# A change to a kernel

A Trainium2 kernel in raw Bass. Each change is traced through the code before it is run; then its result is given, and at the end why.

## The inputs

From the reference program:

~~~python
D_MODEL = 1024
BATCH = 1
SEQ = 512
DEPTH = 2
N_MIXERS = 2
N_SSD_LAYERS = (DEPTH + 1) // 2
N_DSA_LAYERS = DEPTH // 2
EPS = 1e-6
SSD_EXPAND = 2
SSD_D_INNER = SSD_EXPAND * D_MODEL
SSD_HEAD_DIM = 64
SSD_HEADS = SSD_D_INNER // SSD_HEAD_DIM
SSD_GROUPS = 8
SSD_HEADS_PER_GROUP = SSD_HEADS // SSD_GROUPS
SSD_STATE = 128
SSD_CONV = 4
SSD_CHUNK = 128
SSD_GN = SSD_GROUPS * SSD_STATE
SSD_CONV_DIM = SSD_D_INNER + 2 * SSD_GN
SSD_PROJ = SSD_D_INNER + SSD_CONV_DIM + SSD_HEADS
ATT_HEADS = 16
ATT_KV_HEADS = 4
ATT_Q_PER_KV = ATT_HEADS // ATT_KV_HEADS
ATT_HEAD_DIM = 64
IDX_HEADS = 8
IDX_HEAD_DIM = 64
TOPK_MAX = 256
Q_BLOCK = 128
DSA_Q_END = ATT_HEADS * ATT_HEAD_DIM
DSA_K_END = DSA_Q_END + ATT_KV_HEADS * ATT_HEAD_DIM
DSA_V_END = DSA_K_END + ATT_KV_HEADS * ATT_HEAD_DIM
DSA_QI_END = DSA_V_END + IDX_HEADS * IDX_HEAD_DIM
DSA_KI_END = DSA_QI_END + IDX_HEAD_DIM
DSA_PROJ = DSA_KI_END + IDX_HEADS
MOE_GROUPS = 4
MOE_EXPERTS_PER_GROUP = 4
MOE_TOPK = 2
~~~

The reference program's inputs, by name, type and shape:

~~~text
x: float32 [1, 512, 1024]
c: float32 [1, 1024]
ada_w: float32 [2, 1024, 6144]
ada_b: float32 [2, 6144]
norm_mix: float32 [2, 1024]
norm_ffn: float32 [2, 1024]
ssd_w_in: float32 [1, 1024, 6176]
ssd_conv_w: float32 [1, 4, 4096]
ssd_conv_b: float32 [1, 4096]
ssd_dt_bias: float32 [1, 32]
ssd_a_log: float32 [1, 32]
ssd_d: float32 [1, 32]
ssd_norm: float32 [1, 2048]
ssd_w_out: float32 [1, 2048, 1024]
dsa_w_in: float32 [1, 1024, 2120]
dsa_q_norm: float32 [1, 64]
dsa_k_norm: float32 [1, 64]
dsa_w_out: float32 [1, 1024, 1024]
moe_w_group: float32 [2, 1024, 4]
moe_b_group: float32 [2, 4]
moe_w_expert: float32 [2, 1024, 16]
moe_b_expert: float32 [2, 16]
moe_w1: float32 [2, 16, 1024, 256]
moe_w3: float32 [2, 16, 1024, 256]
moe_w2: float32 [2, 16, 256, 1024]
~~~

## The kernel

This version passes the check below. Parts that the changes do not touch are left out, as marked.

~~~python
from contextlib import ExitStack
import numpy as np
import concourse.bass as bass
from concourse import mybir
F32 = mybir.dt.float32
I32 = mybir.dt.int32
ALU = mybir.AluOpType
ACT = mybir.ActivationFunctionType
AX = mybir.AxisListType
P = 128
D = 1024
SEQ = 512
NT = SEQ // P
KD = D // P
# ... lines 15 to 17 left out
DI = 2048
G = 8
HEADS = 32
HD = 64
# ... lines 22 to 25 left out
CT = DI // P
# ... lines 27 to 29 left out
QH, KVH = 16, 4
IH = 8
# ... lines 32 to 36 left out
NE = NG * EG
FH = 256
OVER = 2 * SEQ // (P + 1)
NB = NE + OVER
ADA_SLOT = KD * D
EXPERT_SLOT = KD * 2 * FH + 2 * D
PER_USE = {
    "n_sq": NT, "n_rs": 1, "n_xn": NT, "n_col": 1, "n_tr": KD, "n_ev0": KD // 2, "n_ev1": KD // 2,
    "pe_gate": 2, "d_gate": 2, "x_up": NT,
    "xn_stored": 16, "rt_in": 64, "pe_rt": 1, "d_g": 1, "d_e": 1, "a_r": 2, "d_m": 1, "pe_rank": 1, "d_r": 1,
    "pe_idx": 1, "d_idx": 1, "over_ids": 1,
# ... lines 48 to 54 stand in the diff
def build(nc, t):
    with ExitStack() as ctx:
# ... lines 57 to 59 left out
        def sem(name):
            name = name.split(".")[0]
            if name not in sems:
                sems[name] = ctx.enter_context(nc.semaphore(name))
            return sems[name]
        def count(name, value):
            base, _, use = name.partition(".")
            if use:
                value = value + (int(use) - (base == "x_up")) * PER_USE[base]
            return value + (base in CREDIT)
        def due(value):
            return not isinstance(value, int) or value > 0
        def chunks_before(u):
            tt, kv = max(u, 0) // 4, max(u, 0) % 4
            return 4 * (tt * (tt + 1) // 2) + kv * (tt + 1)
# ... lines 75 to 77 left out
        bank = [ctx.enter_context(nc.psum_tensor(f"bank{i}", [P, 512], F32)) for i in range(8)]
        xn_dram = [nc.dram_tensor(f"xn_rows{l}", (SEQ, D), F32, kind="Internal").ap() for l in range(2)]
        y_dram = nc.dram_tensor("slot_rows", (NB * P, D), F32, kind="Internal").ap()
# ... lines 81 to 86 left out
        after = sb("after", [P, P])
        before = sb("before", [P, P])
# ... lines 89 to 103 left out
        work = sb("work", [P, 18944])
# ... lines 105 to 123 left out
        yT = cv(CT, SEQ)
# ... lines 125 to 143 left out
        gatebc0 = zs[0].rearrange("p a b -> p (a b)")
        xbcT = [xn_flat[:, i * 2048:(i + 1) * 2048].rearrange("p (a b) -> p a b", b=SEQ) for i in range(2)]
        mv = Carve()
        xg = [mv(D) for _ in range(2)]
        xgT = [mv(KD, P) for _ in range(2)]
# ... lines 149 to 155 stand in the diff
        lg = mv(NT, NG + NE)
        gsh, cand, goh, ein, oh1, oh2, m4 = (mv(NT, 4) for _ in range(7))
        prod = mv(NT, NE)
        M1, M2, MM, rank, toff = (mv(NT, NE) for _ in range(5))
        g1, g2, g3, wc1, wc2, mx1, mx2 = (mv(NT) for _ in range(7))
        tot, over, cumi, base2 = (mv(NE) for _ in range(4))
# ... lines 162 to 169 left out
        av = Carve()
# ... lines 171 to 177 left out
        PT = av(4, 4 * P)
        o = av(D)
        oT = av(KD, P)
        kiw = o.rearrange("p (k n) -> p k n", k=KD)
        rel = [oT[:, 4 * i:4 * i + 4, :].rearrange("p a b -> p (a b)") for i in range(2)]
        wiw = av(KD, IH)
        wi = av(NT, IH)
# ... lines 185 to 191 stand in the diff
        w13 = [s[:, 0:KD * 2 * FH].rearrange("p (k f) -> p k f", k=KD) for s in slot]
        w2s = [s[:, KD * 2 * FH:].rearrange("p (k n) -> p k n", k=2) for s in slot]
        gw = [s.rearrange("p (k f) -> p k f", k=KD) for s in slot]
        wo_ssd = [wts[:, i * 4096:(i + 1) * 4096].rearrange("p (c n) -> p c n", c=4) for i in range(3)]
        ada = [ada_buf.rearrange("p (k n) -> p k n", k=KD), yT.rearrange("p c t -> p (c t)").rearrange("p (k n) -> p k n", k=KD)]
        late_sum = [zs[1].rearrange("p a b -> p (a b)"), work[:, upad_at:upad_at + D]]
# ... lines 198 to 202 left out
        ada_d = t["ada_w"].rearrange("l (p k) (j n) -> l j p k n", k=KD, j=6)
        dsa_in = t["dsa_w_in"][0].rearrange("(p k) n -> p k n", k=KD)
        def bc(ap, n):
            return ap.unsqueeze(2).broadcast_to([ap.shape[0], ap.shape[1], n])
# ... lines 207 to 215 left out
        def top_up(eng, filling, per_block):
            for b in range(NE, NB):
                with eng.If(filling < b - NE + 1):
                    for name, n in per_block:
                        eng.sem_inc(sem(name.format(par=b % 2)), n)
        block = ctx.enter_context(nc.Block())
        @block.sync
        def _(sp):
            def load_ada(i, buf, s):
                sp.dma_start(buf, ada_d[i // 6, i % 6]).then_inc(s, 16)
            def load_group(g, par):
                s = sem(f"group_w{par}")
                for dst, col, n in ((0, OFF_X, GC), (GC, OFF_B, NS), (GC + NS, OFF_C, NS), (GC + 2 * NS, OFF_Z, GC)):
# ... lines 229 to 236 stand in the diff
            load_ada(2, ada[0], sem("ada_in"))
            def ssd_loads(g, par, last):
# ... lines 239 to 242 left out
                load_ada(g + 3, ada[0], sem("ada_in"))
            for g in range(G):
                ssd_loads(g, g % 2, g >= G - 2)
                if g == 0:
                    for n in range(0, OVER * P, SEQ):
                        rows = min(SEQ, OVER * P - n)
                        sp.dma_start(y_dram[NE * P + n:NE * P + n + rows, :], t["x"][0, 0:rows, :]).then_inc(sem("rows_set"), 16)
            for c in range(3):
                if c == 0:
                    sp.wait_ge(sem("pe_z"), NT * G)
                sp.dma_start(wo_ssd[c], t["ssd_w_out"][0, c * 512:(c + 1) * 512, :].rearrange("(c p) n -> p c n", p=P)
                             ).then_inc(sem(f"wo_in{c}"), 16)
            sp.wait_ge(sem("pe_wo"), 1)
            sp.dma_start(wo_ssd[0], t["ssd_w_out"][0, 1536:2048, :].rearrange("(c p) n -> p c n", p=P)
                         ).then_inc(sem("wo_in0"), 16)
            sp.wait_ge(sem("d_late"), 1)
            load_ada(11, ada[0], sem("ada_in"))
# ... lines 260 to 267 left out
            def moe_loads(l):
# ... lines 269 to 272 left out
                with sp.Fori(0, NE // 2 - 1) as i:
                    for par in range(2):
                        sp.wait_ge(sem(f"pe_h.{l}"), count(f"pe_h.{l}", i * 2 + par + 1))
                        load_expert(l, i * 2 + par + 2, par)
                        sp.wait_ge(sem(f"pe_o.{l}"), count(f"pe_o.{l}", i * 2 + par + 1))
                        load_w2(l, i * 2 + par + 2, par)
                filling = overflow(sp, l)
                with sp.Fori(NE // 2, (NB + 1) // 2) as i:
                    for par in range(2):
                        with filled(sp, 0, filling, i * 2 + par):
                            e = sp.value_load(ovi[0:1, bass.DynSlice(i * 2 + par - NE, 1)], min_val=0, max_val=NE - 1)
                            sp.wait_ge(sem(f"pe_h.{l}"), count(f"pe_h.{l}", i * 2 + par - 1))
                            load_expert(l, e, par)
# ... lines 286 to 292 stand in the diff
                sp.dma_start(wq[i], dsa_in[:, :, OFF_Q + i * 512:OFF_Q + (i + 1) * 512]).then_inc(sem("wq_in"), 16)
            sp.wait_ge(sem("x_up.2"), count("x_up.2", NT))
            top_up(sp, filling, (("exp13_{par}", 32), ("exp2_{par}", 16)))
            sp.dma_start(wqi, dsa_in[:, :, OFF_QI:OFF_QI + 512]).then_inc(sem("wqi_in"), 16)
            for i in range(2):
                sp.dma_start(kiw[:, :, i * HD:(i + 1) * HD], dsa_in[:, :, OFF_KI:OFF_KI + HD]).then_inc(sem("wqi_in"), 16)
                sp.dma_start(qkw[i * HD:(i + 1) * HD, 0:1], t["dsa_q_norm"].rearrange("o (d a) -> d (o a)", a=1)).then_inc(sem("wqi_in"), 16)
                sp.dma_start(qkw[i * HD:(i + 1) * HD, 1:2], t["dsa_k_norm"].rearrange("o (d a) -> d (o a)", a=1)).then_inc(sem("wqi_in"), 16)
            sp.dma_start(wiw, dsa_in[:, :, OFF_WI:OFF_WI + IH]).then_inc(sem("wqi_in"), 16)
# ... lines 302 to 305 left out
            for i in range(NT):
                sp.wait_ge(sem("x_up.4"), count("x_up.4", i + 1))
# ... lines 308 to 310 left out
        def _(pool):
# ... lines 312 to 352 left out
            def step(g, j, par, last):
# ... lines 354 to 369 left out
                pool.tensor_tensor(yb, yb, zs[par][:, j], ALU.mult).then_inc(sem("p_y"), 1)
# ... lines 371 to 388 left out
            def moe(l):
# ... lines 390 to 392 left out
                filling = overflow(pool, l)
                def gather(b):
                    if due(2 * (b - 1)):
                        pool.wait_ge(sem(f"pe_t.{l}"), count(f"pe_t.{l}", 2 * (b - 1)))
                    pool.indirect_dma_start(xg[b % 2], None, xn_dram[l],
                                            bass.IndirectOffsetOnAxis(ap=idx[:, b:b + 1], axis=0)).then_inc(sem(f"gath{l}_{b % 2}"), 16)
                for b in range(NE):
                    gather(b)
                for b in range(NE, NB):
                    with pool.If(filling > b - NE):
                        gather(b)
                for i in range(2):
                    pool.wait_ge(sem(f"y_stored_{i}.{l}"), count(f"y_stored_{i}.{l}", 16 * (NE // 2)))
                for b in range(NE, NB):
# ... lines 407 to 418 stand in the diff
            for tt in range(NT):
                pool.wait_ge(sem("d_hss"), tt + 1)
                pool.tensor_scalar(hrs, hss, 1.0 / HD, EPS, ALU.mult, ALU.add)
# ... lines 422 to 425 left out
        def _(pe):
            credit(pe, [n for n in CREDIT if n[:2] == "pe"])
            def mm(out, lhsT, rhs, k, n):
                return pe.matmul(out, lhsT, rhs, start=(k == 0), stop=(k == n - 1))
# ... lines 430 to 444 left out
            def gate(i, banks):
                for k in range(KD):
                    last = pe.matmul(bank[banks[k // 4]][:, (k % 4) * P:(k % 4 + 1) * P],
                                     modcol[:, 3 * i + 2, k:k + 1].broadcast_to([P, P]), ident[:], start=True, stop=True)
                    if k % 4 == 3:
                        last.then_inc(sem(f"pe_gate.{i}"), 1)
# ... lines 451 to 455 left out
            pe.wait_ge(sem("d_first"), 1)
            ada_columns(ada[0][:, 0]).then_inc(sem("pe_ada"), 1)
            pe.wait_ge(sem("d_first"), 2)
# ... lines 459 to 547 left out
            def group(g, par, last, even):
                for j in range(NT):
                    scan_in(g, par, j)
                    if not last:
# ... lines 552 to 557 stand in the diff
                    if not last:
                        project_z(g + 1, 1 - par, j)
                pe.wait_ge(sem("d_ps"), g + 1)
                ada_columns(ada[0][:, 0]).then_inc(sem("pe_ad"), 1)
                turn_y(g, NT - 1)
            pe.wait_ge(sem("d_ada"), 2)
            with pe.Fori(0, G // 2 - 1) as i:
                group(i * 2, 0, False, i)
                group(i * 2 + 1, 1, False, i)
            group(G - 2, 0, False, G // 2 - 1)
# ... lines 568 to 584 stand in the diff
                gate(i, (2, 3))
                hT_ready(i)
                pe.wait_ge(sem(f"rt_in.{l}"), count(f"rt_in.{l}", 64))
                for tt in range(NT):
                    for k in range(KD):
                        last = mm(bank[4][:, tt * 20:(tt + 1) * 20], hT[:, k, tt * P:(tt + 1) * P], rtw[:, k], k, KD)
# ... lines 591 to 599 left out
                def turn_rows(b, par, n):
                    pe.wait_ge(sem(f"gath{l}_{par}"), count(f"gath{l}_{par}", n * 16 + 16))
                    for hh in range(2):
                        if due(b):
                            pe.wait_ge(sem(f"t_ev{hh}.{l}"), count(f"t_ev{hh}.{l}", b))
# ... lines 605 to 608 left out
                def up(b, par, n):
                    pe.wait_ge(sem(f"t_ev0.{l}"), count(f"t_ev0.{l}", b + 1))
                    pe.wait_ge(sem(f"t_ev1.{l}"), count(f"t_ev1.{l}", b + 1))
# ... lines 612 to 617 left out
                def turn_hidden(b, par):
                    pe.wait_ge(sem(f"d_hid.{l}"), count(f"d_hid.{l}", b + 1))
                    if due(b):
                        pe.wait_ge(sem(f"a_ht.{l}"), count(f"a_ht.{l}", b))
                    for k in range(2):
                        last = pe.transpose(bank[4][:, k * P:(k + 1) * P], hid[:, k:FH:2], ident[:])
                    last.then_inc(sem(f"pe_ht.{l}"), 1)
# ... lines 625 to 632 stand in the diff
                        for k in range(2):
                            last = mm(bank[6 + hh][:], hidT[:, k, :], w2s[par][:, k, hh * 512:(hh + 1) * 512], k, 2)
                    last.then_inc(sem(f"pe_o.{l}"), 1)
# ... lines 636 to 654 left out
                filling = overflow(pe, l)
# ... lines 656 to 669 left out
            pe.wait_ge(sem("x_up.1"), count("x_up.1", NT))
            pe.wait_ge(sem("d_late"), 2)
            ada_columns(late_sum[0])
            ada_columns(late_sum[1], KD).then_inc(sem("pe_ada"), 1)
            filling = moe(0)
# ... lines 675 to 680 left out
            for j in range(5):
                if due(j - 1):
                    pe.wait_ge(sem("a_qi"), j - 1)
                for k in range(KD):
                    lw = wqi[:, k, j * P:(j + 1) * P] if j < 4 else kiw[:, k, :]
                    last = mm(bank[j % 2][:], lw, hT[:, k, :], k, KD)
                last.then_inc(sem("pe_qi"), 1)
            for tt in range(NT):
                for k in range(KD):
# ... lines 690 to 711 stand in the diff
                        pe.wait_ge(sem("qk_ev"), n - 1)
# ... lines 713 to 716 left out
            for tt in range(NT):
# ... lines 718 to 722 left out
                for i in range(3):
# ... lines 724 to 731 stand in the diff
                tt, kv = u // 4, u % 4
                w = (tt + 1) * P
                for i in range(4):
                    h = 4 * kv + i
                    rows = slice((h % 2) * HD, (h % 2 + 1) * HD)
# ... lines 737 to 740 left out
            def attend(u):
                tt, kv = u // 4, u % 4
                base = chunks_before(u)
                if u % 4 == 0:
                    if due(2 * tt):
                        pe.wait_ge(sem("d_xo"), 2 * tt)
# ... lines 747 to 758 stand in the diff
                        last = mm(bank[6 + h // 8][:, (h % 8) * HD:(h % 8 + 1) * HD], PT[:, c, i * P:(i + 1) * P],
                                  V[:, c, kv * HD:(kv + 1) * HD], c, tt + 1)
                last.then_inc(sem("pe_pv"), 1)
            def project_out(tt):
                pe.wait_ge(sem("d_o"), tt + 1)
# ... lines 764 to 770 left out
                for hh in range(2):
                    for k in range(KD):
                        last = mm(bank[6 + hh][:], oT[:, k, :], wo_dsa[:, k, hh * 512:(hh + 1) * 512], k, KD)
                    last.then_inc(sem("pe_xo"), 1)
# ... lines 775 to 781 left out
            pe.wait_ge(sem("d_xo"), 8)
            moe(1)
        @block.scalar
        def _(act):
            credit(act, [n for n in CREDIT if n[0] == "a"])
            def copy(out, in_):
                return act.activation(out, in_, ACT.Copy)
            def squares(i):
                for tt in range(NT):
                    if i > 0:
                        act.wait_ge(sem("x_up"), (i - 1) * NT + tt + 1)
                    act.activation(xn[:, tt], x[:, tt], ACT.Square, accum_out=ssq[:, i, tt:tt + 1]).then_inc(sem(f"n_sq.{i}"), 1)
# ... lines 794 to 865 left out
                    act.wait_ge(sem("p_y"), count("p_y", m + 1))
# ... lines 867 to 886 left out
            def moe(l):
                i = 1 + 2 * l
                squares(i)
                act.wait_ge(sem(f"x_up.{i}"), count(f"x_up.{i}", NT))
# ... lines 891 to 903 left out
                def turned(b, par):
# ... lines 905 to 910 left out
                    act.drain().then_inc(sem(f"t_ev1.{l}"), 1)
                def gate_tanh(b, par):
# ... lines 913 to 915 left out
                    act.activation(mth, bank[2 + par][:, 0:FH], ACT.Tanh, scale=0.5).then_inc(sem(f"a_mt.{l}"), 1)
                def hidden_turned(b):
                    act.wait_ge(sem(f"pe_ht.{l}"), count(f"pe_ht.{l}", b + 1))
# ... lines 919 to 931 stand in the diff
                turned(0, 0)
                gate_tanh(0, 0)
                turned(1, 1)
# ... lines 935 to 949 stand in the diff
                filling = overflow(act, l)
                with act.If(filling > 0):
# ... lines 952 to 958 stand in the diff
                            hidden_turned(b - 1)
# ... lines 960 to 983 stand in the diff
                    act.wait_ge(sem("pe_qk"), n + 1)
# ... lines 985 to 990 stand in the diff
                if due(tt):
                    act.wait_ge(sem("d_hss"), tt)
                act.activation(sqs[:, 0:512], bank[b0][:], ACT.Square)
                act.activation(sqs[:, 512:1024], bank[b0 + 1][:], ACT.Square)
# ... lines 995 to 1002 stand in the diff
                w = (tt + 1) * P
                base = chunks_before(u)
# ... lines 1005 to 1016 stand in the diff
                        copy(oT[:, 4 * hh:4 * hh + 4, :].rearrange("p a b -> p (a b)"), bank[4 + hh][:]).then_inc(sem("ot_ev"), 1)
            moe(1)
        @block.vector
        def _(dve):
# ... lines 1021 to 1024 left out
            def ts_(out, a, s1_, s2_, op0, op1=ALU.bypass):
                if s2_ is None:
                    dve.tensor_scalar(out, a, s1_, None, op0)
                else:
                    dve.tensor_scalar(out, a, s1_, s2_, op0, op1)
                dve.drain()
            def stt(out, a, s, b, op0, op1):
                return dve.scalar_tensor_tensor(out=out, in0=a, scalar=s, in1=b, op0=op0, op1=op1)
# ... lines 1033 to 1035 left out
            def ada_sum(buf, chunks, out=None):
                for k in chunks:
                    if k == 0:
                        ins = dve.tensor_scalar(buf[:, 0], buf[:, 0], cond[:, 0:1], None, ALU.mult)
                    else:
                        ins = stt(out if k == KD - 1 and out is not None else buf[:, 0], buf[:, k], cond[:, k:k + 1],
                                  buf[:, 0], ALU.mult, ALU.add)
                    if k < KD - 1:
                        dve.drain()
                return ins
            def ada_out(i, at=0):
                return dve.tensor_tensor(modcol[:, i, :], bank[7][:, GC + at:GC + at + KD], adab[:, i, :], ALU.add)
            def norm(i):
# ... lines 1049 to 1054 left out
                stt(acol[:, i], modcol[:, 3 * i + 1], 1.0, normw[:, i], ALU.add, ALU.mult).then_inc(sem(f"n_col.{i}"), 1)
# ... lines 1056 to 1060 left out
            def gate(i, banks, dst):
                for hh in range(2):
                    dve.wait_ge(sem(f"pe_gate.{i}"), count(f"pe_gate.{i}", hh + 1))
                    dve.tensor_copy(dst.rearrange("p (q k) -> p k q", k=KD)[:, 4 * hh:4 * hh + 4, :],
# ... lines 1065 to 1074 stand in the diff
                    ada_out(n).then_inc(sem("d_ada"), 1)
            dve.wait_ge(sem("a_c"), 1)
            stt(cond[:], cond[:], 1.0, ccol[:], ALU.add, ALU.mult)
            dve.drain()
            ts_(cond[:], cond[:], 0.5, None, ALU.mult)
# ... lines 1080 to 1102 left out
            stt(aa, dt, -1.0, rep(alog, NT), ALU.mult, ALU.mult).then_inc(sem("d_a"), 1)
# ... lines 1104 to 1113 left out
            def conv(gn, par, j):
                n = gn * NT + j
                dve.wait_ge(sem("a_xe"), n + 1)
                for k in range(3):
                    ins = stt(cacc[j % 2], upad[j % 2][:, k:k + SEQ], gp[par][:, j, k:k + 1], cacc[j % 2], ALU.mult, ALU.add)
# ... lines 1119 to 1133 left out
            def heads(ap):
                return ap.rearrange("p (h d) -> p h d", d=HD)
            def group(g, par, last):
                hs = bass.DynSlice(g * JH, JH)
                for j in range(NT):
                    m = g * NT + j
                    dve.wait_ge(sem("pe_xt"), m + 1)
                    dve.tensor_tensor(heads(xdt), heads(bank[3][:, 0:GC]), bc(dt[:, j, hs], HD), ALU.mult).then_inc(sem("d_xdt"), 1)
                    if due(m):
                        dve.wait_ge(sem("p_y"), count("p_y", m))
                    dve.tensor_tensor(heads(skip), heads(bank[3][:, 0:GC]), bc(dsk[:, hs], HD), ALU.mult).then_inc(sem("d_skip"), 1)
# ... lines 1145 to 1165 left out
                    elif j < NT - 1:
                        dve.tensor_tensor(heads(state), heads(state), bc(s3[:, j, hs], HD), ALU.mult)
                        dve.drain()
                        dve.wait_ge(sem("pe_st"), count("pe_st", g * (NT - 1) + j + 1))
                        dve.tensor_tensor(state, state, bank[7][:, 0:GC], ALU.add).then_inc(sem("d_st"), 1)
                    if not last:
# ... lines 1172 to 1177 stand in the diff
                    if j == 1:
                        ada_sum(ada[0], range(3, 6))
                    if j == 2:
                        ada_sum(ada[0], range(6, KD)).then_inc(sem("d_ps"), 1)
# ... lines 1182 to 1184 left out
            with dve.Fori(0, G // 2 - 1) as i:
                group(i * 2, 0, False)
# ... lines 1187 to 1198 stand in the diff
                dve.drain()
                dve.tensor_tensor(x[:, tt], x[:, tt], xn[:, tt], ALU.add).then_inc(sem("x_up.1"), 1)
            def onehot(dst, vals, mx):
                red(mx, vals, ALU.max)
                tt_(cand, vals, bc(mx, 4), ALU.is_equal)
# ... lines 1204 to 1206 left out
            def moe(l):
# ... lines 1208 to 1218 left out
                dve.tensor_tensor(gsh, lg[:, :, 0:NG], bc(mx1, 4), ALU.subtract).then_inc(sem(f"d_g.{l}"), 1)
# ... lines 1220 to 1294 left out
                dve.tensor_copy(idx, bank[6][:, 0:NB]).then_inc(sem(f"d_idx.{l}"), 1)
# ... lines 1296 to 1303 left out
                def hidden(b, par):
                    dve.wait_ge(sem(f"a_mt.{l}"), count(f"a_mt.{l}", b + 1))
# ... lines 1306 to 1310 left out
                def result(b, par, n):
# ... lines 1312 to 1318 stand in the diff
                hidden(1, 1)
                turned(2, 0)
                result(0, 0, 0)
# ... lines 1322 to 1331 left out
                filling = overflow(dve, l)
                with dve.If(filling > 0):
                    turned(NE, 0)
                with dve.Fori(NE // 2, (NB + 1) // 2) as ii:
                    for par in range(2):
                        b, n = ii * 2 + par, ii + par
                        with filled(dve, 0, filling, b):
                            hidden(b, par)
                        with filled(dve, -1, filling, b):
                            turned(b + 1, 1 - par)
# ... lines 1342 to 1355 stand in the diff
            top_up(dve, filling, (("t_ev0", 1), ("d_hid", 1), ("d_yo", 1)))
            gate(2, (2, 3), gatebc1)
            dve.wait_ge(sem("pe_wi"), 1)
            dve.tensor_scalar(wi.rearrange("p t h -> p (t h)"), bank[2][:, 0:NT * IH], IH ** -0.5, None, ALU.mult).then_inc(sem("d_wi"), 1)
            dve.tensor_copy(sel[:, 0, 0:P], causal[:])
            dve.drain()
            def index(tt):
                w = (tt + 1) * P
                s = sel[:, tt, 0:w]
                n = (tt - 1) * IH
                for h in range(IH):
                    dve.wait_ge(sem("a_rel"), n + h + 1)
                    if h == 0:
                        dve.tensor_scalar(s, rel[(n + h) % 2][:, 0:w], wi[:, tt, 0:1], None, ALU.mult).then_inc(sem("d_acc"), 1)
                    else:
                        stt(s, rel[(n + h) % 2][:, 0:w], wi[:, tt, h:h + 1], s, ALU.mult, ALU.add).then_inc(sem("d_acc"), 1)
                    dve.drain()
            def choose(tt):
                w = (tt + 1) * P
                s = sel[:, tt, 0:w]
                tt_(sel[:, tt, tt * P:w], sel[:, tt, tt * P:w], causal[:], ALU.add)
                for _ in range(TOPK // 8):
                    dve.max(out=max8, in_=s)
                    dve.drain()
                    dve.match_replace(out=s, in_to_replace=max8, in_values=s, imm_value=TAKEN)
# ... lines 1381 to 1388 stand in the diff
                dve.tensor_reduce(hss, sqs.rearrange("p (h d) -> p h d", d=HD), AX.X, ALU.add).then_inc(sem("d_hss"), 1)
# ... lines 1390 to 1392 left out
                for i in range(2):
                    dve.tensor_tensor(heads(qkn[:, i * 512:(i + 1) * 512]), heads(bank[b0 + i][:]),
                                      bc(hrs[:, 8 * i:8 * i + 8], HD), ALU.mult)
                for i in range(2):
# ... lines 1397 to 1405 stand in the diff
                    dve.wait_ge(sem("pe_s"), 4 * u + i + 1)
# ... lines 1407 to 1433 stand in the diff
          "moe_w_group", "moe_b_group", "moe_w_expert", "moe_b_expert", "moe_w1", "moe_w3", "moe_w2"]
def kernel(**inputs):
# ... lines 1436 to 1445 left out
    result = run_bass_kernel_spmd(nc, [arrays], core_ids=[0])
    return result.results[0]["out"]
~~~

## The check

Each version is built for the chip and then run in the instruction-level simulator with its race detector on. The run must end, and the outputs must be finite and agree with the reference within bounds. A version can fail by a data race, a semaphore race, a deadlock, NaN or inf, wrong values, a read of memory that it has not written, or a refusal by the build. The simulator fills memory that was never written with NaN and refuses most reads of bytes that still belong to an earlier tile.

## Change 1, to the kernel above

~~~diff
--- before.py
+++ after.py
@@ -48,7 +48,7 @@
     "exp13_0": 32 * ((NB + 1) // 2), "exp13_1": 32 * (NB // 2), "exp2_0": 16 * ((NB + 1) // 2), "exp2_1": 16 * (NB // 2),
     "y_stored_0": 16 * ((NB + 1) // 2), "y_stored_1": 16 * (NB // 2),
     "pe_t": 2 * NB, "t_ev0": NB, "t_ev1": NB, "pe_h": NB, "a_mt": NB, "d_hid": NB, "pe_ht": NB, "a_ht": NB, "pe_o": NB,
-    "a_yo": NB, "d_yo": NB, "yg_0": 32 * (NT // 2), "yg_1": 32 * (NT // 2),
+    "d_yo": NB, "yg_0": 32, "yg_1": 32, "yg_2": 32, "yg_3": 32,
 }
 CREDIT = ("pe_df", "pe_st", "pe_yt", "d_bt", "a_ex", "a_yn", "a_ye", "d_skip", "d_cb", "d_w", "d_y", "d_st", "d_mu",
           "d_ad", "p_y")
@@ -149,7 +149,7 @@
         mth, mh1, hid = mv(FH), mv(FH), mv(FH)
         hidT = mv(2, P)
         yo = [mv(D) for _ in range(2)]
-        yg = [[mv(D) for _ in range(2)] for _ in range(2)]
+        yg = [[mv(D) for _ in range(2)] for _ in range(2)] + [xg, [v.rearrange("p k t -> p (k t)") for v in xgT]]
         gatebc = mv(D)
         rtw = mv(KD, NG + NE)
         rtb = mv(NG + NE)
@@ -185,7 +185,8 @@
         hss, hrs = av(QK_HEADS), av(QK_HEADS)
         qkw = av(2)
         max8 = av(8)
-        nmx, rsum, rinv = av(4, 4), av(QH), av(QH)
+        nmx, rinv = av(4, 4), av(QH)
+        rsum = av(2, QH)
         gatebc1 = av(D)
         Sm = [xn_flat[:, i * 2048:(i + 1) * 2048].rearrange("p (a b) -> p a b", b=SEQ) for i in range(2)]
         sqs = xn_flat[:, 0:QK_HEADS * HD]
@@ -229,8 +230,8 @@
                     sp.dma_start(gw[par][:, :, dst:dst + n], w_in[:, :, bass.DynSlice(g * n + col, n)]).then_inc(s, 16)
             sp.dma_start(x[:], t["x"][0].rearrange("(t p) d -> p t d", p=P)).then_inc(sem("x_in"), 16)
             for n in range(2):
-                for hh in range(2):
-                    sp.dma_start(ada[n][:, 4 * hh:4 * hh + 4], ada_d[0, n][:, 4 * hh:4 * hh + 4]).then_inc(sem(f"ada_first{n}{hh}"), 16)
+                for q in range(4):
+                    sp.dma_start(ada[n][:, 2 * q:2 * q + 2], ada_d[0, n][:, 2 * q:2 * q + 2]).then_inc(sem(f"ada_first{n}{q}"), 16)
             load_group(0, 0)
             load_group(1, 1)
             sp.wait_ge(sem("pe_ada"), 1)
@@ -286,7 +287,7 @@
                             sp.wait_ge(sem(f"pe_o.{l}"), count(f"pe_o.{l}", i * 2 + par - 1))
                             load_w2(l, e, par)
                 return filling
-            sp.wait_ge(sem("pe_wo"), 4)
+            sp.wait_ge(sem("pe_wo"), 3 + NT)
             filling = moe_loads(0)
             sp.wait_ge(sem("d_late"), 2)
             for i in range(2):
@@ -407,12 +408,10 @@
                     with pool.If(filling > b - NE):
                         pool.wait_ge(sem(f"y_stored_{b % 2}.{l}"), count(f"y_stored_{b % 2}.{l}", 16 * (b // 2 + 1)))
                 for tt in range(NT):
-                    if due(tt - 1):
-                        pool.wait_ge(sem(f"x_up.{2 + 2 * l}"), count(f"x_up.{2 + 2 * l}", tt - 1))
                     for c in range(2):
-                        pool.indirect_dma_start(yg[tt % 2][c], None, y_dram,
+                        pool.indirect_dma_start(yg[tt][c], None, y_dram,
                                                 bass.IndirectOffsetOnAxis(ap=sloti[:, c, tt:tt + 1], axis=0)
-                                                ).then_inc(sem(f"yg_{tt % 2}.{l}"), 16)
+                                                ).then_inc(sem(f"yg_{tt}.{l}"), 16)
                 return filling
             moe(0)
             norm(2)
@@ -552,6 +551,8 @@
                         if j == 0:
                             pe.wait_ge(sem(f"group_w{1 - par}"), even * 64 + (64 if par == 0 else 128))
                         project_x(g + 1, 1 - par, j)
+                    elif j == 0:
+                        gate(0, (0, 1))
                     if j > 0:
                         turn_y(g, j - 1)
                     scan_out(g, par, j)
@@ -568,17 +569,23 @@
             group(G - 1, 1, True, G // 2 - 1)
             pe.wait_ge(sem("a_ye"), count("a_ye", G * NT))
             pe.wait_ge(sem("d_ad"), count("d_ad", G))
-            gate(0, (0, 1))
             pe.wait_ge(sem("d_gate.0"), count("d_gate.0", 2))
-            for c in range(CT):
-                if c % 4 == 0:
-                    pe.wait_ge(sem(f"wo_in{(c // 4) % 3}"), 16 * (c // 12 + 1))
-                for tt in range(NT):
-                    for hh in range(2):
-                        last = mm(bank[2 * tt + hh][:], yT[:, c, tt * P:(tt + 1) * P],
-                                  wo_ssd[(c // 4) % 3][:, c % 4, hh * 512:(hh + 1) * 512], c, CT)
-                if c % 4 == 3:
-                    last.then_inc(sem("pe_wo"), 1)
+            def project(c, tt):
+                for hh in range(2):
+                    last = mm(bank[2 * tt + hh][:], yT[:, c, tt * P:(tt + 1) * P],
+                              wo_ssd[(c // 4) % 3][:, c % 4, hh * 512:(hh + 1) * 512], c, CT)
+                return last
+            for c4 in range(CT // 4 - 1):
+                pe.wait_ge(sem(f"wo_in{c4}"), 16)
+                for c in range(4 * c4, 4 * c4 + 4):
+                    for tt in range(NT):
+                        last = project(c, tt)
+                last.then_inc(sem("pe_wo"), 1)
+            pe.wait_ge(sem("wo_in0"), 32)
+            for tt in range(NT):
+                for c in range(CT - 4, CT):
+                    last = project(c, tt)
+                last.then_inc(sem("pe_wo"), 1)
             def moe(l):
                 i = 1 + 2 * l
                 norm(i)
@@ -625,8 +632,6 @@
                 def down(b, par, n):
                     pe.wait_ge(sem(f"a_ht.{l}"), count(f"a_ht.{l}", b + 1))
                     pe.wait_ge(sem(f"exp2_{par}.{l}"), count(f"exp2_{par}.{l}", n * 16 + 16))
-                    if due(b):
-                        pe.wait_ge(sem(f"a_yo.{l}"), count(f"a_yo.{l}", b))
                     if due(b):
                         pe.wait_ge(sem(f"d_yo.{l}"), count(f"d_yo.{l}", b))
                     for hh in range(2):
@@ -690,22 +695,24 @@
                     last = mm(bank[2][:, tt * IH:(tt + 1) * IH], hT[:, k, tt * P:(tt + 1) * P], wiw[:, k], k, KD)
             last.then_inc(sem("pe_wi"), 1)
             pe.wait_ge(sem("a_qi"), 5)
-            n = 0
-            for tt in range(1, NT):
+            def index(tt):
                 w = (tt + 1) * P
+                if tt > 2:
+                    pe.wait_ge(sem("qk_ev"), 3 * (tt - 2))
                 for h in range(IH):
+                    n = (tt - 1) * IH + h
                     if due(n - 1):
                         pe.wait_ge(sem("a_rel"), n - 1)
                     rows = slice((h % 2) * HD, (h % 2 + 1) * HD)
                     pe.matmul(bank[6 + n % 2][:, 0:w], qiT[rows, h // 2, tt * P:(tt + 1) * P], kiT[rows, 0:w],
                               start=True, stop=True).then_inc(sem("pe_is"), 1)
-                    n += 1
+            index(1)
             pe.wait_ge(sem("wq_in"), 32)
             pe.wait_ge(sem("wkv_in"), 16)
             pe.wait_ge(sem("d_wi"), 1)
-            pe.wait_ge(sem("a_rel"), 3 * IH)
             def turn_qk(tt):
                 pe.wait_ge(sem("d_qkn"), tt + 1)
+                pe.wait_ge(sem("a_rel"), IH * min(tt + 2, NT - 1))
                 for gi in range(3):
                     n = 3 * tt + gi
                     if due(n - 1):
@@ -724,8 +731,12 @@
                     for k in range(KD):
                         last = mm(bank[b0 + i][:], hT[:, k, tt * P:(tt + 1) * P], (wq[0], wq[1], wkv)[i][:, k, :], k, KD)
                 last.then_inc(sem("pe_qkv"), 1)
-                if tt > 0:
+                if tt == 0:
+                    index(2)
+                else:
                     turn_qk(tt - 1)
+                if tt == 1:
+                    index(3)
             turn_qk(NT - 1)
             pe.wait_ge(sem("qk_ev"), 12)
             def scores(u):
@@ -747,12 +758,14 @@
                 pe.wait_ge(sem("a_exp"), 4 * u + 4)
                 for c in range(tt + 1):
                     n = base + c
-                    if due(n - 1):
-                        pe.wait_ge(sem("pt_ev"), n - 1)
+                    if due(n // 2):
+                        pe.wait_ge(sem(("a_pt", "d_pt")[n % 2]), n // 2)
                     for i in range(4):
                         last = pe.transpose(bank[4 + n % 2][:, i * P:(i + 1) * P], Sm[u % 2][:, i, c * P:(c + 1) * P], ident[:])
                     last.then_inc(sem("pe_pt"), 1)
-                pe.wait_ge(sem("pt_ev"), base + tt + 1)
+                pe.wait_ge(sem("a_pt"), (base + tt + 2) // 2)
+                if due((base + tt + 1) // 2):
+                    pe.wait_ge(sem("d_pt"), (base + tt + 1) // 2)
                 for i in range(4):
                     h = 4 * kv + i
                     for c in range(tt + 1):
@@ -919,13 +932,8 @@
                     if due(b):
                         act.wait_ge(sem(f"pe_o.{l}"), count(f"pe_o.{l}", b))
                     copy(hidT.rearrange("p a b -> p (a b)"), bank[4][:, 0:2 * P]).then_inc(sem(f"a_ht.{l}"), 1)
-                def result(b, par, n):
-                    act.wait_ge(sem(f"pe_o.{l}"), count(f"pe_o.{l}", b + 1))
-                    if due(n * 16):
-                        act.wait_ge(sem(f"y_stored_{par}.{l}"), count(f"y_stored_{par}.{l}", n * 16))
-                    copy(yo[par][:, 0:512], bank[6][:]).then_inc(sem(f"a_yo.{l}"), 1)
+                def result(b, par):
                     act.wait_ge(sem(f"d_yo.{l}"), count(f"d_yo.{l}", b + 1))
-                    act.wait_ge(sem(f"a_yo.{l}"), count(f"a_yo.{l}", b + 1))
                     act.dma_start(y_dram.rearrange("(b p) d -> b p d", p=P)[bass.DynSlice(b, 1)].rearrange("o p d -> (o p) d"),
                                   yo[par]).then_inc(sem(f"y_stored_{par}.{l}"), 16)
                 act.wait_ge(sem(f"d_idx.{l}"), count(f"d_idx.{l}", 1))
@@ -935,15 +943,15 @@
                 gate_tanh(1, 1)
                 hidden_turned(0)
                 turned(2, 0)
-                result(0, 0, 0)
+                result(0, 0)
                 def pair(i, turn_last):
                     for par in range(2):
-                        b, n = i * 2 + par, i + par
+                        b = i * 2 + par
                         gate_tanh(b, par)
                         hidden_turned(b - 1)
                         if par == 0 or turn_last:
                             turned(b + 1, 1 - par)
-                        result(b - 1, 1 - par, n - 1)
+                        result(b - 1, 1 - par)
                 with act.Fori(1, NE // 2 - 1) as ii:
                     pair(ii, True)
                 pair(NE // 2 - 1, False)
@@ -952,7 +960,7 @@
                     turned(NE, 0)
                 with act.Fori(NE // 2, (NB + 1) // 2) as ii:
                     for par in range(2):
-                        b, n = ii * 2 + par, ii + par
+                        b = ii * 2 + par
                         with filled(act, 0, filling, b):
                             gate_tanh(b, par)
                         with filled(act, 1, filling, b):
@@ -960,24 +968,23 @@
                         with filled(act, -1, filling, b):
                             turned(b + 1, 1 - par)
                         with filled(act, 1, filling, b):
-                            result(b - 1, 1 - par, n - 1)
+                            result(b - 1, 1 - par)
                 return filling
             filling = moe(0)
             squares(2)
-            top_up(act, filling, (("t_ev1", 1), ("a_mt", 1), ("a_ht", 1), ("a_yo", 1), ("y_stored_{par}", 16)))
+            top_up(act, filling, (("t_ev1", 1), ("a_mt", 1), ("a_ht", 1), ("y_stored_{par}", 16)))
             norm(2)
             for j in range(5):
                 act.wait_ge(sem("pe_qi"), j + 1)
                 copy(qiT[:, j, :] if j < 4 else kiT, bank[j % 2][:]).then_inc(sem("a_qi"), 1)
-            n = 0
-            for tt in range(1, NT):
+            def rectify(tt):
                 w = (tt + 1) * P
                 for h in range(IH):
+                    n = (tt - 1) * IH + h
                     act.wait_ge(sem("pe_is"), n + 1)
                     if due(n - 1):
                         act.wait_ge(sem("d_acc"), n - 1)
                     act.activation(rel[n % 2][:, 0:w], bank[6 + n % 2][:, 0:w], ACT.Relu, scale=HD ** -0.5).then_inc(sem("a_rel"), 1)
-                    n += 1
             def turned_qk(tt):
                 for gi in (0, 1, 2):
                     n = 3 * tt + gi
@@ -985,6 +992,7 @@
                     dst = qT[:, 4 * gi:4 * gi + 4, tt * P:(tt + 1) * P] if gi < 2 else kT[:, :, tt * P:(tt + 1) * P]
                     act.activation(dst, bank[6 + n % 2][:].rearrange("p (a b) -> p a b", b=P), ACT.Copy,
                                    scale=qkw[:, gi // 2:gi // 2 + 1]).then_inc(sem("qk_ev"), 1)
+            rectify(1)
             for tt in range(NT):
                 b0 = 3 * (tt % 2)
                 act.wait_ge(sem("pe_qkv"), tt + 1)
@@ -995,8 +1003,12 @@
                 act.activation(sqs[:, 1024:1280], bank[b0 + 2][:, 0:256], ACT.Square)
                 copy(V[:, tt, :], bank[b0 + 2][:, 256:512]).then_inc(sem("a_v"), 1)
                 act.drain().then_inc(sem("a_sqs"), 1)
-                if tt > 0:
+                if tt == 0:
+                    rectify(2)
+                else:
                     turned_qk(tt - 1)
+                if tt == 1:
+                    rectify(3)
             turned_qk(NT - 1)
             for u in range(16):
                 tt, kv = u // 4, u % 4
@@ -1005,12 +1017,13 @@
                 act.wait_ge(sem("d_nmx"), u + 1)
                 for i in range(4):
                     act.activation(Sm[u % 2][:, i, 0:w], Sm[u % 2][:, i, 0:w], ACT.Exp, bias=nmx[:, kv, i:i + 1],
-                                   accum_out=rsum[:, 4 * kv + i:4 * kv + i + 1]).then_inc(sem("a_exp"), 1)
+                                   accum_out=rsum[:, tt % 2, 4 * kv + i:4 * kv + i + 1]).then_inc(sem("a_exp"), 1)
                 for c in range(tt + 1):
-                    act.wait_ge(sem("pe_pt"), base + c + 1)
-                    if due(u):
-                        act.wait_ge(sem("pe_pv"), u)
-                    copy(PT[:, c, :], bank[4 + (base + c) % 2][:]).then_inc(sem("pt_ev"), 1)
+                    if (base + c) % 2 == 0:
+                        act.wait_ge(sem("pe_pt"), base + c + 1)
+                        if due(u):
+                            act.wait_ge(sem("pe_pv"), u)
+                        copy(PT[:, c, :], bank[4][:]).then_inc(sem("a_pt"), 1)
                 if kv == 3:
                     for hh in range(2):
                         act.wait_ge(sem("pe_ot"), 2 * tt + hh + 1)
@@ -1065,10 +1078,10 @@
                                     bank[banks[hh]][:].rearrange("p (k q) -> p k q", k=4)).then_inc(sem(f"d_gate.{i}"), 1)
             def first_pieces():
                 for n in range(2):
-                    dve.wait_ge(sem(f"ada_first{n}0"), 16)
-                    ada_sum(ada[n], range(0, 4))
-                    dve.wait_ge(sem(f"ada_first{n}1"), 16)
-                    ada_sum(ada[n], range(4, KD)).then_inc(sem("d_first"), 1)
+                    for q in range(4):
+                        dve.wait_ge(sem(f"ada_first{n}{q}"), 16)
+                        ins = ada_sum(ada[n], range(2 * q, 2 * q + 2))
+                    ins.then_inc(sem("d_first"), 1)
                 dve.wait_ge(sem("par_in"), 160)
                 for n in range(2):
                     dve.wait_ge(sem("pe_ada"), n + 1)
@@ -1172,6 +1185,8 @@
                         conv(g + 1, 1 - par, j)
                         z_silu(g + 1, 1 - par, j)
                         conv_silu(g + 1, 1 - par, j)
+                    elif j == 0:
+                        gate(0, (0, 1), gatebc0)
                     if j == 0:
                         dve.wait_ge(sem("ada_in"), g * 16 + 16)
                         ada_sum(ada[0], range(0, 3))
@@ -1187,12 +1202,12 @@
                 group(i * 2 + 1, 1, False)
             group(G - 2, 0, False)
             group(G - 1, 1, True)
-            gate(0, (0, 1), gatebc0)
+            dve.wait_ge(sem("p_y"), count("p_y", G * NT))
             for n in range(2):
                 dve.wait_ge(sem("ada_in"), 16 * (G + 1 + n))
                 ada_sum(ada[0], range(KD), late_sum[n]).then_inc(sem("d_late"), 1)
-            dve.wait_ge(sem("pe_wo"), 4)
             for tt in range(NT):
+                dve.wait_ge(sem("pe_wo"), 3 + tt + 1)
                 for hh in range(2):
                     half = slice(hh * 512, (hh + 1) * 512)
                     dve.tensor_tensor(xn[:, tt, half], bank[2 * tt + hh][:], gatebc0[:, half], ALU.mult)
@@ -1312,7 +1327,9 @@
                     dve.wait_ge(sem(f"pe_o.{l}"), count(f"pe_o.{l}", b + 1))
                     if due(n * 16):
                         dve.wait_ge(sem(f"y_stored_{par}.{l}"), count(f"y_stored_{par}.{l}", n * 16))
-                    dve.tensor_copy(yo[par][:, 512:], bank[7][:]).then_inc(sem(f"d_yo.{l}"), 1)
+                    dve.tensor_tensor(yo[par][:, 0:512], bank[6][:], gatebc[:, 0:512], ALU.mult)
+                    dve.tensor_tensor(yo[par][:, 512:], bank[7][:], gatebc[:, 512:], ALU.mult)
+                    dve.drain().then_inc(sem(f"d_yo.{l}"), 1)
                 turned(0, 0)
                 hidden(0, 0)
                 turned(1, 1)
@@ -1342,14 +1359,11 @@
                         with filled(dve, 1, filling, b):
                             result(b - 1, 1 - par, n - 1)
                 for tt in range(NT):
-                    dve.wait_ge(sem(f"yg_{tt % 2}.{l}"), count(f"yg_{tt % 2}.{l}", 32 * (tt // 2 + 1)))
-                    a, b = yg[tt % 2]
-                    ts_(a, a, wc1[:, tt:tt + 1], None, ALU.mult)
-                    stt(a, b, wc2[:, tt:tt + 1], a, ALU.mult, ALU.add)
+                    dve.wait_ge(sem(f"yg_{tt}.{l}"), count(f"yg_{tt}.{l}", 32))
+                    stt(x[:, tt], yg[tt][0], wc1[:, tt:tt + 1], x[:, tt], ALU.mult, ALU.add)
                     dve.drain()
-                    dve.tensor_tensor(a, a, gatebc, ALU.mult)
-                    dve.drain()
-                    dve.tensor_tensor(x[:, tt], x[:, tt], a, ALU.add).then_inc(sem(f"x_up.{2 + 2 * l}"), 1)
+                    stt(x[:, tt], yg[tt][1], wc2[:, tt:tt + 1], x[:, tt], ALU.mult, ALU.add
+                        ).then_inc(sem(f"x_up.{2 + 2 * l}"), 1)
                 return filling
             filling = moe(0)
             norm(2)
@@ -1381,8 +1395,8 @@
                     dve.drain()
                 dve.tensor_scalar(s, s, TAKEN * 0.5, NEG, ALU.is_gt, ALU.mult)
                 dve.drain()
-            for tt in range(1, NT):
-                index(tt)
+            index(1)
+            choose(1)
             for tt in range(NT):
                 b0 = 3 * (tt % 2)
                 dve.wait_ge(sem("a_sqs"), tt + 1)
@@ -1397,9 +1411,10 @@
                     dve.tensor_tensor(qkn[:, D:].rearrange("p (h r d) -> p r h d", r=2, d=HD)[:, i],
                                       heads(bank[b0 + 2][:, 0:KVH * HD]), bc(hrs[:, QH:], HD), ALU.mult)
                 dve.drain().then_inc(sem("d_qkn"), 1)
-                if tt < NT - 1:
-                    choose(tt + 1)
-            for u in range(16):
+                if tt < 2:
+                    index(tt + 2)
+                    choose(tt + 2)
+            def mask_scores(u):
                 tt, kv = u // 4, u % 4
                 w = (tt + 1) * P
                 for i in range(4):
@@ -1407,27 +1422,44 @@
                     if i == 0:
                         if due(chunks_before(u - 1)):
                             dve.wait_ge(sem("pe_pt"), chunks_before(u - 1))
+                        if u > 3:
+                            dve.wait_ge(sem("a_exp"), 4 * (u - 3))
                     dve.tensor_tensor_reduce(out=Sm[u % 2][:, i, 0:w], in0=bank[i][:, 0:w], in1=sel[:, tt, 0:w],
                                              scale=HD ** -0.5, scalar=-3e38, op0=ALU.add, op1=ALU.max,
                                              accum_out=nmx[:, kv, i:i + 1]).then_inc(sem("d_sm"), 1)
                 dve.drain()
                 dve.tensor_scalar(nmx[:, kv], nmx[:, kv], -1.0, None, ALU.mult).then_inc(sem("d_nmx"), 1)
-                if kv == 3:
-                    dve.wait_ge(sem("a_exp"), 4 * u + 4)
-                    dve.reciprocal(rinv, rsum)
-                    dve.drain()
-                    dve.wait_ge(sem("pe_pv"), u + 1)
-                    for hh in range(2):
-                        dve.tensor_tensor(heads(o[:, hh * 512:(hh + 1) * 512]), heads(bank[6 + hh][:]),
-                                          bc(rinv[:, 8 * hh:8 * hh + 8], HD), ALU.mult)
-                    dve.drain().then_inc(sem("d_o"), 1)
-                    for hh in range(2):
-                        half = slice(hh * 512, (hh + 1) * 512)
-                        dve.wait_ge(sem("pe_xo"), 2 * tt + hh + 1)
-                        dve.tensor_tensor(o[:, half], bank[6 + hh][:], gatebc1[:, half], ALU.mult).then_inc(sem("d_xo"), 1)
-                    dve.drain()
-                    dve.tensor_tensor(x[:, tt], x[:, tt], o, ALU.add).then_inc(sem("x_up.3"), 1)
-                    dve.drain()
+            def turned_out(u):
+                base = chunks_before(u)
+                for c in range(u // 4 + 1):
+                    if (base + c) % 2 == 1:
+                        dve.wait_ge(sem("pe_pt"), base + c + 1)
+                        if due(u):
+                            dve.wait_ge(sem("pe_pv"), u)
+                        dve.tensor_copy(PT[:, c, :], bank[5][:]).then_inc(sem("d_pt"), 1)
+            def output(tt):
+                dve.wait_ge(sem("a_exp"), 16 * (tt + 1))
+                dve.reciprocal(rinv, rsum[:, tt % 2])
+                dve.drain()
+                dve.wait_ge(sem("pe_pv"), 4 * (tt + 1))
+                for hh in range(2):
+                    dve.tensor_tensor(heads(o[:, hh * 512:(hh + 1) * 512]), heads(bank[6 + hh][:]),
+                                      bc(rinv[:, 8 * hh:8 * hh + 8], HD), ALU.mult)
+                dve.drain().then_inc(sem("d_o"), 1)
+                for hh in range(2):
+                    half = slice(hh * 512, (hh + 1) * 512)
+                    dve.wait_ge(sem("pe_xo"), 2 * tt + hh + 1)
+                    dve.tensor_tensor(o[:, half], bank[6 + hh][:], gatebc1[:, half], ALU.mult).then_inc(sem("d_xo"), 1)
+                dve.drain()
+                dve.tensor_tensor(x[:, tt], x[:, tt], o, ALU.add).then_inc(sem("x_up.3"), 1)
+                dve.drain()
+            for u in range(17):
+                if u < 16:
+                    mask_scores(u)
+                if u > 0:
+                    turned_out(u - 1)
+                    if u % 4 == 0:
+                        output(u // 4 - 1)
             moe(1)
 INPUTS = ["x", "c", "ada_w", "ada_b", "norm_mix", "norm_ffn", "ssd_w_in", "ssd_conv_w", "ssd_conv_b", "ssd_dt_bias",
           "ssd_a_log", "ssd_d", "ssd_norm", "ssd_w_out", "dsa_w_in", "dsa_q_norm", "dsa_k_norm", "dsa_w_out",
~~~

### Trace

1. The hunks, in order.
- PER_USE: `a_yo` goes; `yg_0`..`yg_3` at 32 each.
- `yg` grows to four pairs, slot 2 on `xg` and slot 3 on flat views of `xgT`.
- `rsum` becomes `av(2, QH)`, 16 floats more.
- sync: first ada loads in quarters, `ada_first{n}{q}`; `pe_wo` wait 4 becomes 3 + NT.
- gpsimd: combine gathers go to `yg[tt]`, the `x_up` wait is gone.
- tensor: `gate(0, (0, 1))` moves into the last group; output projection ordered by tt at its end; `a_yo` wait gone; `index(2)`, `index(3)` move between QKV projections; `pt_ev` splits into `a_pt`, `d_pt`.
- scalar: `result` only stores; `rectify` is interleaved; only even chunks are copied.
- vector: quarters in `first_pieces`; gate(0) moved; per-tt `pe_wo`; `result` evacuates banks 6 and 7 times `gatebc`; combine straight into x; index/choose interleaved; attention split into `mask_scores`, `turned_out`, `output`.

2. Quarters. Each DMA has its own semaphore, waited at 16. `ada_sum` over range(2q, 2q+2) meets k = 0..7 in order and drains after every k below 7; the k = 7 instruction raises `d_first`. Two raises, as PE expects.

3. Aliased `yg`. Can the gather into `xg` or `xgT` meet a pending PE read or an evacuation into them? Pool first waits `y_stored_i` at 16*(NE//2), then per filled overflow block. A store follows `d_yo`, which follows `pe_o`, which follows that block's `up` and transposes on PE; the Trainium skill's TensorE page has matmuls completing in program order. `t_ev0/1` precede `up`. So the slots are dead, and each of four tts has its own. Waits: use 0 needs 32, use 1 needs 64; two gathers of 16 per use. Could the early wq load overlap them? It waits only `d_late` 2 after the expert loads, and under the old code it would already have run beside live `xgT`; the late ada source `ada[0]` it waits for is `ada_buf`, of exactly two wq sizes. The address line is left out.

4. Result. `down(b)` waits `d_yo` b, now raised by a drain after both `tensor_tensor` writes, so banks 6 and 7 are free. `yo[par]` is rewritten after vector's own `y_stored` n*16 wait. One PSUM and one SBUF input is legal. Is `gatebc` written by then? PE writes gate banks 2, 3 before routing, and `up` later writes those banks (`bank[2 + par]` is read by `gate_tanh`), so vector's copy must precede block 0; the copying line is left out. `top_up` no longer names `a_yo`, and no printed use remains.

5. Combine. x + wc1*gate*y1 + wc2*gate*y2 equals the old sum. A drain stands between the two in-place `stt`; the second raises `x_up`. The squares of that norm wait for `x_up` tt by tt. Overflow rows that no token owns are not selected.

6. Gate(0) on PE in group 7, j = 0: are banks 0 and 1 idle? No `project_x` or `project_z` runs for a group 8. Group 7's own projections ended in group 6; scan_in(7, 0) needs x, B and C, hence all four `conv_silu`, which on vector follow `a_xe` and `z_silu`. The bank numbers and that wait are left out; no printed scan line uses 0 or 1 (3 and 7 appear). modcol[2] was written around group 0; the `d_ps` wait of group 6 is later.

7. gate(0) on vector writes `gatebc0` = `zs[0]`, while pool multiplies by `zs[par]`. Group 6 (par 0) is m = 24..27. In group 7, j = 0, m = 28, vector has just waited `p_y` at count 28, so all four reads are finished. Group 7 itself uses `zs[1]`. `late_sum[0]` is `zs[1]`; the removed gate wait had covered it, and the new `p_y` wait at G*NT = 32 covers it now.

8. Projection. c4 = 0..2 raise `pe_wo` to 3; sync reloads `wo_ssd[0]` at 1; PE waits `wo_in0` 32, then c = 12..15 per tt, raising to 7. start at c = 0, stop at c = 15, each bank its own group. Vector waits 4 + tt and reads banks 2tt, 2tt+1 while PE writes higher ones. Expert loads wait 7. The `d_gate.0` 2 wait protects banks 0, 1.

9. Index interleave, banks 6/7. n = 0..7 in index(1). index(2), n = 8..15, waits `a_rel` n-1. turn_qk(0) waits `a_rel` 8*2 = 16. index(3) waits `qk_ev` 3, so the three turned pieces are out. turn_qk(1) waits 24. Cycle? Scalar does QKV 0, rectify(2), QKV 1, turned_qk(0), rectify(3); vector does d_qkn 1, index(2), d_qkn 2, index(3). Rectify at n = 16 needs `d_acc` 15, and index(2) gives 16. No ring.
Now sqs, V and qT are written while qiT is still read: an alias? Their addresses are left out; printed `sqs` is on xn_flat. Adding the natural sizes in the carve (qT 4096, kT 2048, V 1024, qiT 2048, kiT 512, sel 2048, qkn 1536, PT, o, oT, gatebc1 5120, small pieces about 210) gives some 18640 of 18944, so separate places would fit, `rsum` growth included. That is an estimate.

10. Chunk parity. Chunk n uses bank 4 + n%2; earlier chunks of its parity number n//2, the wait. At u = 4 (tt = 1, base 4): N = 6, `a_pt` (4+1+2)//2 = 3, `d_pt` 3. At u = 0: 1 and none. At u = 15: base 36, N = 40, 20 and 20. PT writes wait `pe_pv` u on both engines.

11. Deadlock? Vector does mask_scores(u+1) before turned_out(u), so PE must issue scores(u+1) before attend(u). The driving loop is left out; the two-deep Sm and the unchanged wait on chunks_before(u-1) fit that order. Then mask_scores(u+1) needs attend(u-1) transposes, whose `d_pt` came from turned_out(u-1) earlier. attend(4) needs `d_xo` 2 from output(0), which runs at u = 4 after mask_scores(4) and turned_out(3).

12. nmx: mask_scores(u), u > 3, waits `a_exp` 4*(u-3), exactly the exps of u-4 on that kv. rsum: exp of u = 8 rewrites half 0 only after `d_nmx` 9, which vector issues after output(0) has read it and drained. At u = 16 the last turned_out(15) and output(3) run. output's pe_pv wait is 4*(tt+1), and o is reused after `pe_xo`.

13. Weighing. No printed line fails. The riskiest new access is vector's early write of `gatebc0` over `zs[0]`, closed by `dve.wait_ge(sem("p_y"), count("p_y", m))` at m = 28. Left over are unseen bank numbers, buffer addresses and the PE attention loop; a fault there could be a race, a hang or wrong values. The forecast is a pass.

Verdict before the run: it passes the check (chance of passing: 77 in 100).

### Result

The version passed the check.

## Why change 1 passed

A near version failed with a data race:

~~~text
RaceCondition: Single-core race (core 0)
WRITE(work) without proper synchronization with prior op READ(work) which is Pool instruction #239, but this WRITE is only synchronized with Pool instructions through #237.
Prior Instruction I-906 :  PL TensorTensor out=[dt.float32@work_set+14088:[[18944, 128], [1, 256]]] in=[dt.float32@work_set+14088:[[18944, 128], [1, 256]], dt.float32@work_set+9984:[[18944, 128], [1, 256]]] op=AluOpType.mult  update:S[p_y]++1
[cut]
~~~

From that version to this one:

~~~diff
--- before.py
+++ after.py
@@ -1203,4 +1203,5 @@
             group(G - 2, 0, False)
             group(G - 1, 1, True)
+            dve.wait_ge(sem("p_y"), count("p_y", G * NT))
             for n in range(2):
                 dve.wait_ge(sem("ada_in"), 16 * (G + 1 + n))
~~~

The weak spot is vector's write of `late_sum[0]`, which is `zs[1]` flattened. Pool reads that buffer throughout group 7 in `pool.tensor_tensor(yb, yb, zs[par][:, j], ALU.mult).then_inc(sem("p_y"), 1)`. Inside the loop vector waits `count("p_y", m)` before writing `skip`; its last trip is m = 31, which covers 31 of the 32 multiplies.

In the kernel before the change, vector's `gate(0, (0, 1), gatebc0)` stood after the last group. It waited for `pe_gate`, which PE raised only after `a_ye` had reached `count("a_ye", G * NT)`; scalar waits `p_y` for m + 1, though the line that raises `a_ye` is left out. Moving the gate into group 7 removed that cover. The new `dve.wait_ge(sem("p_y"), count("p_y", G * NT))` restores it: 32 steps, plus the credit of one.

The near version lacks exactly this line. Its message names I-906, a Pool multiply that updates `p_y`, as Pool #239, while the write is ordered only through #237. The writing instruction is not printed; it is likely the k = 7 step of `ada_sum(ada[0], range(KD), late_sum[0])`.

The deciding rule, from the message and the code: a write must be ordered after the last read of its bytes, and a wait on an engine's increments does not cover what that engine does after the last one counted.

On a chip. No chip run of this version is shown, and a pass in the simulator leaves that open.

The trace in hindsight. The forecast was right. Step 7 decided it: it saw that the removed gate wait had covered `late_sum[0]`, and that the new `p_y` wait at 32 covers it now. The near run confirms that this wait is needed. Steps 3, 4, 6, 9 and 11 leaned on left-out lines: the addresses of `wq`, the copy into `gatebc`, the scan's banks, the carve of the attention buffers, and PE's driving loop for `scores` and `attend`. The pass settles those doubts for the simulator's run only.

To carry over. When a step with waits is moved earlier, list what its waits also ordered for the code left behind. Then count whether the last wait that remains covers the final reader of a reused buffer, or stops one short as m = 31 of 32 does here.
